# Mixer attention: the probabilities-times-V product moved one unit later, with a new PSUM layout for the turned probabilities

A Trainium2 kernel in raw Bass, reviewed for correctness before it was run.

## The reference

~~~python
import jax
import jax.numpy as jnp
from jax import lax
import numpy as np
D_MODEL = 1024
BATCH = 1
SEQ = 256
DEPTH = 2
HEAD_DIM = 64
DIL_PATTERNS = ((128, 1), (512, 4), (2048, 16))
DIL_HEADS_PER_GROUP = 4
DIL_HEADS = len(DIL_PATTERNS) * DIL_HEADS_PER_GROUP
DIL_QBLOCK = 64
NA_HEADS = 8
GRID_W = 64
NA_ROWS_MAX = 8
NA_COLS = 16
NA_QCOLS = 16
D_FF = 2816
ROPE_THETA = 10000.0
RMS_EPS = 1e-6
NEG_INF = -1e30
DIL_QKV = 3 * DIL_HEADS * HEAD_DIM
NA_QKV = 3 * NA_HEADS * HEAD_DIM
IN_WIDTH = DIL_QKV + NA_QKV + 2 * D_MODEL
kernel_name = 'hybrid_dilated_neighbourhood_macaron'
def rms_norm(x, g):
    x32 = x.astype(jnp.float32)
    y = x32 * lax.rsqrt(jnp.mean(x32 * x32, axis=-1, keepdims=True) + RMS_EPS)
    return (y * g.astype(jnp.float32)).astype(x.dtype)
def swiglu(x, w_up, w_down):
    gate, up = jnp.split(x @ w_up, 2, axis=-1)
    return (jax.nn.silu(gate) * up) @ w_down
def rotary(t, pos):
    half = HEAD_DIM // 2
    inv_freq = ROPE_THETA ** (-jnp.arange(half, dtype=jnp.float32) / half)
    ang = pos.astype(jnp.float32)[:, None] * inv_freq[None, :]
    cos = jnp.cos(ang).astype(t.dtype)
    sin = jnp.sin(ang).astype(t.dtype)
    t1, t2 = t[..., :half], t[..., half:]
    return jnp.concatenate([t1 * cos - t2 * sin, t2 * cos + t1 * sin], axis=-1)
def dilated_window_attention(q, k, v, dilation, half):
    b, g, s, hd = q.shape
    sub_len = s // dilation
    bq = min(DIL_QBLOCK, sub_len)
    nb = -(-sub_len // bq)
    padded = nb * bq
    nk = bq + 2 * half
    def to_sub(t):
        return t.reshape(b, g, sub_len, dilation, hd).transpose(0, 1, 3, 2, 4)
    qs = jnp.pad(to_sub(q), ((0, 0), (0, 0), (0, 0), (0, padded - sub_len), (0, 0)))
    qs = qs.reshape(b, g, dilation, nb, bq, hd)
    key_idx = np.arange(nb)[:, None] * bq + np.arange(nk)[None, :]
    kpad = ((0, 0), (0, 0), (0, 0), (half, padded - sub_len + half), (0, 0))
    ks = jnp.pad(to_sub(k), kpad)[:, :, :, key_idx]
    vs = jnp.pad(to_sub(v), kpad)[:, :, :, key_idx]
    q_pos = np.arange(nb)[:, None] * bq + np.arange(bq)[None, :]
    k_pos = key_idx - half
    rel = k_pos[:, None, :] - q_pos[:, :, None]
    valid = (np.abs(rel) <= half) & (k_pos[:, None, :] >= 0) & (k_pos[:, None, :] < sub_len)
    scores = jnp.einsum('bgrnqd,bgrnkd->bgrnqk', qs, ks).astype(jnp.float32) * (hd ** -0.5)
    scores = jnp.where(valid, scores, NEG_INF)
    m = jnp.max(scores, axis=-1, keepdims=True)
    p = jnp.exp(scores - m)
    den = jnp.sum(p, axis=-1)
    o = jnp.einsum('bgrnqk,bgrnkd->bgrnqd', p.astype(v.dtype), vs).astype(jnp.float32) / den[..., None]
    lse = m[..., 0] + jnp.log(den)
    o = o.reshape(b, g, dilation, padded, hd)[:, :, :, :sub_len]
    o = o.transpose(0, 1, 3, 2, 4).reshape(b, g, s, hd)
    lse = lse.reshape(b, g, dilation, padded)[..., :sub_len].transpose(0, 1, 3, 2).reshape(b, g, s)
    return o, lse
def neighbourhood_attention(q, k, v, rel_bias):
    b, nh, s, hd = q.shape
    rows = s // GRID_W
    kr = min(NA_ROWS_MAX, rows)
    n_cb = GRID_W // NA_QCOLS
    kcw = 2 * NA_QCOLS
    q_cols = np.arange(GRID_W).reshape(n_cb, NA_QCOLS)
    key_cols = (np.clip(np.arange(n_cb) * NA_QCOLS - NA_QCOLS // 2, 0, GRID_W - kcw)[:, None]
                + np.arange(kcw)[None, :])
    win_lo = np.clip(q_cols - NA_COLS // 2, 0, GRID_W - NA_COLS)
    col_valid = ((key_cols[:, None, :] >= win_lo[:, :, None])
                 & (key_cols[:, None, :] < win_lo[:, :, None] + NA_COLS))
    col_idx = np.clip(key_cols[:, None, :] - q_cols[:, :, None] + NA_COLS - 1, 0, 2 * NA_COLS - 2)
    row_ids = np.arange(rows)
    row_lo = np.clip(row_ids - kr // 2, 0, rows - kr)
    row_idx = row_lo[:, None] + np.arange(kr)[None, :] - row_ids[:, None] + NA_ROWS_MAX - 1
    bias = rel_bias.astype(jnp.float32)[:, row_idx][..., col_idx]
    bias = jnp.where(col_valid[:, :, None, :], bias.transpose(1, 0, 3, 4, 2, 5), NEG_INF)
    kg = k.reshape(b, nh, rows, GRID_W, hd)
    vg = v.reshape(b, nh, rows, GRID_W, hd)
    q_rows = q.reshape(b, nh, rows, n_cb, NA_QCOLS, hd).transpose(2, 0, 1, 3, 4, 5)
    scale = hd ** -0.5
    def one_row(args):
        q_r, lo, bias_r = args
        k_r = lax.dynamic_slice_in_dim(kg, lo, kr, axis=2)[:, :, :, key_cols]
        v_r = lax.dynamic_slice_in_dim(vg, lo, kr, axis=2)[:, :, :, key_cols]
        sc = jnp.einsum('bhcqd,bhrckd->bhcqrk', q_r, k_r).astype(jnp.float32) * scale + bias_r
        p = jax.nn.softmax(sc.reshape(b, nh, n_cb, NA_QCOLS, kr * kcw), axis=-1).reshape(sc.shape)
        return jnp.einsum('bhcqrk,bhrckd->bhcqd', p.astype(v.dtype), v_r)
    out = lax.map(one_row, (q_rows, jnp.asarray(row_lo, dtype=jnp.int32), bias))
    return out.reshape(rows, b, nh, GRID_W, hd).transpose(1, 2, 0, 3, 4).reshape(b, nh, s, hd)
def hybrid_mixer(h, w_in, rel_bias, w_branch_a, w_branch_b, w_out, pos):
    b, s, _ = h.shape
    proj = h @ w_in
    a_qkv = proj[..., :DIL_QKV]
    b_qkv = proj[..., DIL_QKV:DIL_QKV + NA_QKV]
    gate_a, gate_b = jnp.split(jax.nn.sigmoid(proj[..., DIL_QKV + NA_QKV:]), 2, axis=-1)
    def heads(t, n):
        return t.reshape(b, s, n, HEAD_DIM).transpose(0, 2, 1, 3)
    qa, ka, va = (heads(t, DIL_HEADS) for t in jnp.split(a_qkv, 3, axis=-1))
    qa, ka = rotary(qa, pos), rotary(ka, pos)
    outs, lses = [], []
    for gi, (window, dilation) in enumerate(DIL_PATTERNS):
        grp = slice(gi * DIL_HEADS_PER_GROUP, (gi + 1) * DIL_HEADS_PER_GROUP)
        o, lse = dilated_window_attention(qa[:, grp], ka[:, grp], va[:, grp], dilation, (window // 2) // dilation)
        outs.append(o)
        lses.append(lse)
    mix_w = jax.nn.softmax(jnp.stack(lses), axis=0)
    ya = jnp.sum(mix_w[..., None] * jnp.stack(outs), axis=0).astype(h.dtype)
    ya = ya.transpose(0, 2, 1, 3).reshape(b, s, DIL_HEADS_PER_GROUP * HEAD_DIM)
    qb, kb, vb = (heads(t, NA_HEADS) for t in jnp.split(b_qkv, 3, axis=-1))
    yb = neighbourhood_attention(qb, kb, vb, rel_bias)
    yb = yb.transpose(0, 2, 1, 3).reshape(b, s, NA_HEADS * HEAD_DIM)
    merged = gate_a * (ya @ w_branch_a) + gate_b * (yb @ w_branch_b)
    return merged @ w_out
def setup_inputs(seed: int = 0) -> dict:
    key = jax.random.key(seed)
    ks = jax.random.split(key, 14)
    f32 = jnp.float32
    def normal(k, shape, scale):
        return jax.random.normal(k, shape, f32) * scale
    def gain(k, shape):
        return 1.0 + 0.05 * jax.random.normal(k, shape, f32)
    return {
        'x': normal(ks[0], (BATCH, SEQ, D_MODEL), 1.0),
        'ffn1_norm': gain(ks[1], (DEPTH, D_MODEL)),
        'ffn1_w_up': normal(ks[2], (DEPTH, D_MODEL, 2 * D_FF), D_MODEL ** -0.5),
        'ffn1_w_down': normal(ks[3], (DEPTH, D_FF, D_MODEL), D_FF ** -0.5),
        'mix_norm': gain(ks[4], (DEPTH, D_MODEL)),
        'w_in': normal(ks[5], (DEPTH, D_MODEL, IN_WIDTH), D_MODEL ** -0.5),
        'na_rel_bias': normal(ks[6], (DEPTH, NA_HEADS, 2 * NA_ROWS_MAX - 1, 2 * NA_COLS - 1), 0.1),
        'w_branch_a': normal(ks[7], (DEPTH, DIL_HEADS_PER_GROUP * HEAD_DIM, D_MODEL), (DIL_HEADS_PER_GROUP * HEAD_DIM) ** -0.5),
        'w_branch_b': normal(ks[8], (DEPTH, NA_HEADS * HEAD_DIM, D_MODEL), (NA_HEADS * HEAD_DIM) ** -0.5),
        'w_out': normal(ks[9], (DEPTH, D_MODEL, D_MODEL), D_MODEL ** -0.5),
        'ffn2_norm': gain(ks[10], (DEPTH, D_MODEL)),
        'ffn2_w_up': normal(ks[11], (DEPTH, D_MODEL, 2 * D_FF), D_MODEL ** -0.5),
        'ffn2_w_down': normal(ks[12], (DEPTH, D_FF, D_MODEL), D_FF ** -0.5),
        'final_norm': gain(ks[13], (D_MODEL,)),
    }
def reference(x, ffn1_norm, ffn1_w_up, ffn1_w_down, mix_norm, w_in, na_rel_bias, w_branch_a,
              w_branch_b, w_out, ffn2_norm, ffn2_w_up, ffn2_w_down, final_norm):
    pos = jnp.arange(x.shape[1])
    for l in range(DEPTH):
        x = x + 0.5 * swiglu(rms_norm(x, ffn1_norm[l]), ffn1_w_up[l], ffn1_w_down[l])
        x = x + hybrid_mixer(rms_norm(x, mix_norm[l]), w_in[l], na_rel_bias[l], w_branch_a[l],
                             w_branch_b[l], w_out[l], pos)
        x = x + 0.5 * swiglu(rms_norm(x, ffn2_norm[l]), ffn2_w_up[l], ffn2_w_down[l])
    return rms_norm(x, final_norm)
_drawn_inputs = setup_inputs
def setup_inputs(seed=0):
    import zlib
    import numpy as np
    out = dict(_drawn_inputs(seed))
    spreads = {}
    factors = {'mix_norm': 3.63, 'na_rel_bias': 3.984}
    for name, (base, spread) in spreads.items():
        noise = np.random.default_rng([zlib.crc32(name.encode()), seed]).standard_normal(out[name].shape)
        drawn = base * np.exp(spread * noise) if base else spread * noise
        out[name] = jnp.asarray(drawn.astype(out[name].dtype))
    for name, factor in factors.items():
        out[name] = (out[name] * factor).astype(out[name].dtype)
    return out
~~~

## The kernel before

This version passed the check below.

Parts that the change does not touch are left out, as marked.

~~~python
from contextlib import ExitStack
import concourse.bass as bass
import numpy as np
from concourse import mybir
ALU = mybir.AluOpType
ACT = mybir.ActivationFunctionType
F32 = mybir.dt.float32
F32R = mybir.dt.float32r
BF16 = mybir.dt.bfloat16
P = 128
SEQ = 256
TT = SEQ // P
D = 1024
KT = D // P
DEPTH = 2
D_FF = 2816
HD = 64
HALF = HD // 2
DIL_PATTERNS = ((128, 1), (512, 4), (2048, 16))
GROUPS = len(DIL_PATTERNS)
GROUP_HEADS = 4
DIL_HEADS = GROUPS * GROUP_HEADS
NA_HEADS = 8
HEADS = DIL_HEADS + NA_HEADS
GRID_W = 64
NA_COLS = 16
REL_ROWS, REL_COLS = 15, 31
DIL_W = DIL_HEADS * HD
STRIDE = DIL_PATTERNS[1][1]
RUN = SEQ // STRIDE
assert all(d % STRIDE == 0 for _, d in DIL_PATTERNS[1:]) and P % RUN == 0
NA_W = NA_HEADS * HD
NA_AT = 3 * DIL_W
GATE_AT = NA_AT + 3 * NA_W
EPS = 1e-6
NEG_INF = -1e30
NB = 512
GAP = 1920
UNIT = 2048
RING = 3
FC = 256
CHUNKS = D_FF // FC
F_UNITS = 3 * CHUNKS
M_UNITS = 30
L_UNITS = 2 * F_UNITS + M_UNITS
F1_AT, M_AT, F2_AT = 0, F_UNITS, F_UNITS + M_UNITS
assert F_UNITS % RING == 0 and M_UNITS % RING == 0
PHASES = 3
PAIRS = HEADS // 2
DIL_PAIRS = DIL_HEADS // 2
NA_BLOCKS = GRID_W // NA_COLS
NA_KCOLS = 2 * NA_COLS
ROWS_N = SEQ // GRID_W
NA_KEYS = ROWS_N * NA_KCOLS
NA_Q = SEQ // NA_BLOCKS
REL_SPAN = 2 * ROWS_N - 1
STRIP = (REL_SPAN - 1) * REL_COLS + NA_KCOLS + NA_COLS
NA_KINDS = 3
KIND = (0, 1, 1, 2)
assert NA_COLS * NA_HEADS == P and NA_KEYS == P and 2 * NA_Q == P and NA_BLOCKS == 2 * TT
V_AT, VC_AT, NQ_AT, G_AT, BA_AT, BB_AT, O_AT = 6, 8, 9, 15, 23, 24, 26
PROJ_CHUNKS = 12
QK_CHUNKS = (0, 1, 2, 5, 6)
Y_AT = 22
C_MASK = 0
C_BLOCK = C_MASK + TT * SEQ
C_NAMASK = C_BLOCK + (GROUPS - 1) * P
C_COS = C_NAMASK + GRID_W
C_SIN = C_COS + TT * HALF
C_IDENT = C_SIN + TT * HALF
C_ALL = C_IDENT + P
def chunk_steps(i):
    if i < 4:
        return (2 * i, 2 * i + 1)
    if i == 4:
        return (VC_AT,)
    return (NQ_AT + 2 * (i - 5), NQ_AT + 2 * (i - 5) + 1)
def step_chunk(m):
    for i in range(PROJ_CHUNKS):
        if m in chunk_steps(i):
            return i, chunk_steps(i).index(m)
    return None, 0
def pair_step(p):
    return NQ_AT + p if p < DIL_PAIRS else G_AT + 1 + p - DIL_PAIRS
def step_pair(m):
    for p in range(PAIRS):
        if pair_step(p) == m:
            return p
    return None
def build(nc, x_in, gains, w_up, w_down, w_in, rel_bias, w_a, w_b, w_out, consts, out):
    bias_rows = nc.dram_tensor("bias_rows", [DEPTH, P, NA_HEADS, TT, NA_KEYS], F32, kind="Internal").ap()
    bias_strips = nc.dram_tensor("bias_strips", [DEPTH, P, STRIP], F32, kind="Internal").ap()
    bias_kinds = nc.dram_tensor("bias_kinds", [P, NA_KINDS, DEPTH, REL_SPAN * NA_KCOLS], F32, kind="Internal").ap()
    v_rows = nc.dram_tensor("v_rows", [DEPTH, SEQ, NA_W], F32, kind="Internal").ap()
    with ExitStack() as ctx:
        def sb(name, shape, dt=F32):
            return ctx.enter_context(nc.sbuf_tensor(name, shape, dt))
        def sem(name):
            return ctx.enter_context(nc.semaphore(name))
# ... lines 100 to 105 left out
        a_both = sb("a_both", [P, KT, 2, SEQ], F32R)
        qT = sb("qT", [P, PAIRS, SEQ])
        kT = sb("kT", [P, PAIRS, SEQ])
        v = sb("v", [P, TT, DIL_W])
        v_near = sb("v_near", [P, NA_BLOCKS, NA_W])
# ... lines 111 to 115 left out
        probs = sb("probs", [P, 2, TT, SEQ])
        probsT = sb("probsT", [P, 2, TT, SEQ])
        o_dil = sb("o_dil", [P, DIL_HEADS, TT, HD])
        y = sb("y", [P, TT, GROUP_HEADS * HD + NA_W])
        yT_hi = sb("yT_hi", [P, 6, SEQ], F32R)
        yT_lo = sb("yT_lo", [P, 6, SEQ], F32R)
        top = sb("top", [P, HEADS, TT])
        neg_top = sb("neg_top", [P, HEADS, TT])
        den = sb("den", [P, HEADS, TT])
        rden = sb("rden", [P, 2, TT])
        mix = sb("mix", [P, 5, GROUP_HEADS * TT])
# ... lines 127 to 145 left out
        u_low, u_sum, tanh_u, v_low = (blocks(flat_gates, 4 + i) for i in range(4))
        flat_probsT = probsT[:, :, :, :].rearrange("p a t k -> p (a t k)")
        hT, half_rstd_rows = blocks(flat_probsT, 0), flat_probsT[:, NB:NB + SEQ]
        last_hT_hi, last_hT_lo = yT_hi[:, 0:2, :], yT_lo[:, 0:2, :]
# ... lines 150 to 157 left out
        sin = cst[:, C_SIN:C_IDENT].rearrange("p (t d) -> p t d", t=TT)
        ident = cst[:, C_IDENT:C_ALL]
        mean_sq4, rstd, half_rstd, half_rstd2, minus_half, eps4 = (stat[:, i, :] for i in range(6))
        half_sums = stat[:, 6:8, :]
        banks = [ctx.enter_context(nc.psum_tensor(f"banks{i}", [P, 2, NB], F32)) for i in range(4)]
        bank = [banks[i // 2][:, i % 2, :] for i in range(8)]
        U_BANKS, V_BANKS = banks[0], banks[1]
        TR = (2, 3, 4, 6)
        ROWS = 7
        ACC = ((4, 5), (6, 7))
        PROJ = ((0, 1), (4, 5))
        SC = (6, 7)
        PT, OB = (2, 3), 3
        YT = (6, 7, 2)
        BANK_A = ((0, 1), (6, 7))
        BANK_B = ((4, 2), (5, 3))
        MT = (0, 1)
        x_loaded = [sem(f"x_loaded{g}") for g in range(4)]
        ident_loaded = sem("ident_loaded")
        warm_set = sem("warm_set")
        consts_loaded = sem("consts_loaded")
        gain_loaded = sem("gain_loaded")
        gain_rows_loaded = sem("gain_rows_loaded")
        gain_turned = sem("gain_turned")
        gainT_ready = sem("gainT_ready")
# ... lines 183 to 231 left out
        exp_done = sem("exp_done")
        probsT_done = sem("probsT_done")
        probsT_read = sem("probsT_read")
        pv_done = sem("pv_done")
        rden_done = sem("rden_done")
        o_read = sem("o_read")
        mix_chain = sem("mix_chain")
        mix_exp_in = sem("mix_exp_in")
# ... lines 240 to 258 left out
        GROUP_END = ((0, 0), (0, 1), (1, 0), (1, 1))
        LAST = DEPTH * PHASES
        def groups(ph):
            return GROUP_END if ph == LAST else GROUP4
        def residues(rows):
            return rows.rearrange("(j r) d -> r j d", r=STRIDE)
        def stream_part(tile, r):
            at = r * RUN % P
            return tile[at:at + RUN, r * RUN // P, :]
        def yT_parts(yT, j):
            src = bank[YT[j]][:, :].rearrange("p (f s) -> p f s", f=2)
            if j == 0:
                return [(yT[:, 0:2, :], src)]
            return [(by_residue(yT[:, 2 * j + f, :]), by_block(src[:, f, :])) for f in range(2)]
        def keys(h):
            return SEQ if h < GROUP_HEADS else P
        def first_key_col(c):
            return min(max(c * NA_COLS - NA_COLS // 2, 0), GRID_W - NA_KCOLS)
        def by_block(flat):
            return flat.rearrange("p (c g s) -> p g c s", c=NA_BLOCKS, s=NA_COLS // STRIDE)
        def by_residue(flat):
            return flat.rearrange("p (g c s) -> p g c s", c=NA_BLOCKS, s=NA_COLS // STRIDE)
        def unit_used(eng, l, at, u, c=None):
            n = l * L_UNITS + at + u + 1 + RING
            eng.wait_ge(split_free, n if c is None else n + c * 3)
        def load_x(eng, g):
            t, n = GROUP4[g]
            runs = x[:, t, n * NB:(n + 1) * NB]
            for i in range(P // RUN):
# ... lines 288 to 406 left out
        def _(pool):
# ... lines 408 to 442 left out
            for i in range(NA_KINDS):
                part = kinds[:, i, :, :, :].rearrange("p l d k -> p (l d) k")
                more = na_mask[:, i, :].unsqueeze(1).to_broadcast([P, DEPTH * REL_SPAN, NA_KCOLS])
                pool.tensor_tensor(part, part, more, ALU.add).then_inc(kinds_masked, 1)
            pool.wait_ge(kinds_masked, NA_KINDS)
            pool.dma_start(bias_kinds.rearrange("p i l y -> p (i l y)"),
# ... lines 449 to 463 left out
            for l in range(DEPTH):
# ... lines 465 to 472 left out
                pool.wait_ge(mix_ready, l + 1)
                pool.wait_ge(o_read, l * PAIRS + DIL_PAIRS)
                oh = o_dil[:, :, :, :].rearrange("p h t d -> p (h t) d")
                wts = mix_d[:, :, :].rearrange("p g j -> p (g j)").unsqueeze(2).to_broadcast([P, DIL_HEADS * TT, HD])
# ... lines 477 to 490 left out
        def _(act):
            act.dma_start(ident, consts[:, C_IDENT:C_ALL]).then_inc(ident_loaded, 16)
            act.dma_start(gain_rows[0:DEPTH * PHASES * KT, :],
                          gains[0:LAST, :].rearrange("g (k p) -> (g k) p", p=P)).then_inc(gain_rows_loaded, 16)
            load_x(act, 1)
            def hi(l, at, u, c=None):
                slot = (at + u) % RING
                n = l * L_UNITS + at + u
# ... lines 499 to 588 left out
            def mixer(l):
                ph = l * PHASES + 1
                input_begin(l, ph, M_AT)
                for m in range(M_UNITS):
# ... lines 593 to 596 left out
                    i, _ = step_chunk(m - 1)
                    if i is not None and chunk_steps(i)[-1] == m - 1:
                        if 1 <= i < GROUPS or i == 5:
                            act.wait_ge(rope_done, (l * GROUPS + min(i, GROUPS)) * 2)
                        if i in (6, 7):
                            act.wait_ge(qkT_done, l * 5 + i - 2)
                        for t in range(TT):
# ... lines 604 to 620 left out
                            act.activation(dst, src[:, 0:w], ACT.Copy, scale=rstd[:, t:t + 1]).then_inc(proj_read, 1)
                    p = step_pair(m)
                    if p is not None:
                        for hh in range(2):
                            h = 2 * p + hh
                            act.wait_ge(neg_top_done, l * HEADS + h + 1)
                            for t in range(TT):
                                part = probs[:, hh, t, 0:keys(h)]
                                e = act.activation(part, part, ACT.Exp,
                                                   bias=neg_top[:, h, t:t + 1], accum_out=den[:, h, t:t + 1])
                            e.then_inc(exp_done, 1)
                    for j, i in enumerate(QK_CHUNKS):
                        if m == chunk_steps(i)[-1] + 2:
                            act.wait_ge(qkT_done, l * 5 + j + 1)
                            for s in range(2):
                                ft = bank[PROJ[i % 2][s]][:, :].rearrange("p (f s) -> p f s", f=2)
                                if i < GROUPS:
                                    dst = (qT, kT)[s][:, 2 * i:2 * i + 2, :]
                                else:
                                    at = DIL_PAIRS + 2 * s
                                    dst = (qT, kT)[i - 5][:, at:at + 2, :]
                                is_q = (i < GROUPS and s == 0) or i == 5
                                if i == 5:
                                    for f in range(2):
                                        turned = act.activation(by_block(dst[:, f, :]), by_residue(ft[:, f, :]), ACT.Copy,
                                                                scale=HD ** -0.5)
                                    turned.then_inc(qkT_read, 1)
                                    continue
                                act.activation(dst, ft, ACT.Copy, scale=HD ** -0.5 if is_q else 1.0).then_inc(qkT_read, 1)
                    if m == pair_step(DIL_PAIRS - 1) + 1:
                        act.wait_ge(mix_exp_in, l + 1)
                        act.activation(mix_e[:, :, :], mix_d[:, :, :], ACT.Exp).then_inc(mix_exp, 1)
                    if m == Y_AT:
                        for j in range(3):
                            act.wait_ge(yT_done, l * 3 + j + 1)
                            for dst, src in yT_parts(yT_hi, j):
                                half = act.activation(dst, src, ACT.Copy)
                            half.then_inc(yT_hi_done, 1)
                    if m == O_AT - 1:
                        for g, (t, n) in enumerate(GROUP4):
                            act.wait_ge(mT_done, l * 4 + g + 1)
                            act.activation(a_hi[:, 4 * n:4 * n + 4, t * P:(t + 1) * P],
                                           bank[MT[g % 2]][:, :].rearrange("p (k s) -> p k s", k=4),
                                           ACT.Copy).then_inc(mT_hi, 1)
            def first_quarter_hi(q):
                act.wait_ge((first_arrived, part_arrived[0])[q], 16)
                part = slice(q * NB, (q + 1) * NB)
                act.activation(w_hi[0][:, part], raw[0][:, part], ACT.Copy).then_inc(part_hi, 1)
            def first_hi(a, h):
                act.wait_ge(part_arrived[2 * a + h], 32)
# ... lines 671 to 701 left out
        def _(dve):
            dve.memset(warm[:, :], 0.0).then_inc(warm_set, 1)
            for i in range(2 * RING):
                dve.memset(credits[:, i:i + 1], 0.0).then_inc((lo_done, split_free)[i % 2], 1)
            def lo(l, at, u, c=None):
                slot = (at + u) % RING
                n = l * L_UNITS + at + u
                if c is not None:
                    n = n + c * 3
                dve.wait_ge(hi_done, n + 1)
                dve.tensor_tensor(w_lo[slot][:, :], raw[slot][:, :], w_hi[slot][:, :].bitcast(F32),
                                  ALU.subtract).then_inc(lo_done, 1)
            def update(l, ph, end, g):
# ... lines 715 to 717 left out
                else:
                    unit_used(dve, l, end, -1)
                part = x[:, t, n * NB:(n + 1) * NB]
                factor = 0.5 if (ph - 1) % PHASES == 1 else half_rstd[:, t:t + 1]
                dve.scalar_tensor_tensor(part, bank[ACC[t][n]][:, :], factor, part, ALU.mult, ALU.add).then_inc(x_updated, 1)
            def scaled(g):
                t, n = groups(LAST)[g]
# ... lines 725 to 748 left out
            def end_groups(l):
                dve.wait_ge(gain_loaded, 16)
                for t in range(TT):
# ... lines 752 to 759 left out
                    dve.wait_ge(xg_ready, 2 * t + 2)
                    dve.tensor_scalar(xg[:, t, :], xg[:, t, :], rstd[:, t:t + 1], None, ALU.mult).then_inc(result_ready, 1)
            def next_lo(l, f, at):
                if f == 0 or l < DEPTH - 1:
# ... lines 764 to 819 left out
                turned = qk_rot.rearrange("p t (h s d) -> p t h s d", h=8, s=2)
                c = cos.unsqueeze(2).to_broadcast([P, TT, 8, HALF])
                s = sin.unsqueeze(2).to_broadcast([P, TT, 8, HALF])
                dve.wait_ge(proj_read, l * 16 + 2 * i + 2)
                if i >= 1:
                    dve.wait_ge(qkT_done, l * 5 + i)
                for j, (half, turn) in enumerate(((0, c), (1, s), (1, c), (0, s))):
                    dve.tensor_tensor(rope_tmp[:, j], heads[:, :, :, half, :], turn, ALU.mult).then_inc(rope_part, 1)
                for half, op in ((0, ALU.subtract), (1, ALU.add)):
                    dve.wait_ge(rope_part, l * 12 + 4 * i + 2 * half + 2)
                    dve.tensor_tensor(turned[:, :, :, half, :], rope_tmp[:, 2 * half], rope_tmp[:, 2 * half + 1],
                                      op).then_inc(rope_done, 1)
            def probs_turned(l, h):
                dve.wait_ge(probsT_done, l * HEADS + h + 1)
                if h >= 2:
                    dve.wait_ge(pv_done, l * HEADS + h - 1)
                kts = keys(h) // P
                dve.tensor_copy(probsT[:, h % 2, 0:kts, :],
                                bank[PT[h % 2]][:, 0:kts * SEQ].rearrange("p (k q) -> p k q", k=kts)).then_inc(probsT_read, 1)
            def masked(l, h):
                hh = h % 2
                dve.wait_ge(scores_done, l * HEADS + h + 1)
                if h >= 2:
                    dve.wait_ge(probsT_done, l * HEADS + h - 1)
                dve.memset(wait_carrier[:, :], 0.0)
                for t in range(TT):
                    sc = bank[SC[hh]][:, t * SEQ:t * SEQ + keys(h)]
                    to = probs[:, hh, t, 0:keys(h)]
                    if h < GROUP_HEADS:
                        more = near_mask[:, t, :]
                    elif h < DIL_HEADS:
# ... lines 851 to 856 left out
                r.then_inc(scores_read, 1)
                dve.wait_ge(scores_read, l * HEADS + h + 1)
                dve.tensor_scalar(neg_top[:, h, :], top[:, h, :], -1.0, None, ALU.mult).then_inc(neg_top_done, 1)
            def products_read(l, p):
                src = bank[OB][:, 0:2 * TT * HD].rearrange("p (h t d) -> p h t d", h=2, t=TT)
                if p < DIL_PAIRS:
                    dve.wait_ge(pv_done, l * HEADS + 2 * p + 2)
                    dve.tensor_copy(o_dil[:, 2 * p:2 * p + 2, :, :], src).then_inc(o_read, 1)
                    return
                j = p - DIL_PAIRS
                dve.reciprocal(rden[:, :, :], den[:, 2 * p:2 * p + 2, :]).then_inc(rden_done, 1)
                dve.wait_ge(rden_done, l * (PAIRS - DIL_PAIRS) + j + 1)
                dve.wait_ge(pv_done, l * HEADS + 2 * p + 2)
                at = GROUP_HEADS * HD + 2 * j * HD
                dst = y[:, :, at:at + 2 * HD].rearrange("p t (h d) -> p h t d", h=2)
                dve.tensor_tensor(dst, src, rden[:, :, :].unsqueeze(3).to_broadcast([P, 2, TT, HD]),
                                  ALU.mult).then_inc(o_read, 1)
            def mix_weights(l):
                n = [0]
# ... lines 876 to 894 left out
            def merge(l):
                dve.wait_ge(a_read, l * 4 + 4)
                for g, (t, n) in enumerate(GROUP4):
# ... lines 898 to 904 left out
                                             bank[BANK_B[t][n]][:, :], ALU.add, ALU.mult).then_inc(b_read, 1)
                    if g >= 2:
                        merged_lo(l, g - 2)
                    dve.wait_ge(b_read, l * 4 + g + 1)
                    part = merged[:, t, n * NB:(n + 1) * NB]
                    dve.tensor_tensor(part, part, from_b, ALU.add).then_inc(merged_done, 1)
            def mixer(l):
                ph = l * PHASES + 1
                input_groups(l, ph, M_AT)
                dve.wait_ge(consts_loaded, 16)
                for m in range(M_UNITS):
                    p = step_pair(m)
                    before = step_pair(m - 1)
                    for hh in range(2):
                        if before is not None:
                            probs_turned(l, 2 * before + hh)
                    for hh in range(2):
                        if p is not None:
                            if p == DIL_PAIRS and hh == 0:
                                dve.wait_ge(bias_loaded, (l + 1) * 16)
                            masked(l, 2 * p + hh)
                    if m == O_AT - 1:
                        merge(l)
                    if 0 < m < M_UNITS - 1:
                        lo(l, M_AT, m + 2)
                    if m == O_AT - 1:
                        merged_lo(l, 2)
                        merged_lo(l, 3)
                    if m in (2, 4, 6):
                        rope(l, m // 2 - 1)
                    if before is not None:
                        products_read(l, before)
                    if before == DIL_PAIRS - 1:
                        mix_weights(l)
                    if m == Y_AT:
                        for j in range(3):
                            dve.wait_ge(yT_hi_done, l * 3 + j + 1)
                            for (dst, src), (upper, _) in zip(yT_parts(yT_lo, j), yT_parts(yT_hi, j)):
                                half = dve.tensor_tensor(dst, src, upper.bitcast(F32), ALU.subtract)
                            half.then_inc(yT_lo_done, 1)
                    if m == BA_AT:
                        dve.wait_ge(gates_done, l * 8 + 8)
                        for g, (t, n) in enumerate(GROUP4):
                            if g < 3:
                                dve.wait_ge(a_done, l * 3 + g + 1)
# ... lines 950 to 960 left out
            def first_quarter_lo(q):
                dve.wait_ge(part_hi, q + 1)
                part = slice(q * NB, (q + 1) * NB)
                dve.tensor_tensor(w_lo[0][:, part], raw[0][:, part], w_hi[0][:, part].bitcast(F32),
                                  ALU.subtract).then_inc(part_lo, 1)
            def first_lo(a, h):
                part = slice(h * D, (h + 1) * D)
                if h == 0:
                    dve.wait_ge(part_hi, 3)
                else:
                    dve.wait_ge(hi_done, a + 1)
                half = dve.tensor_tensor(w_lo[a][:, part], raw[a][:, part], w_hi[a][:, part].bitcast(F32), ALU.subtract)
                half.then_inc(part_lo if h == 0 else lo_done, 1)
            dve.wait_ge(gain_turned, 1)
# ... lines 975 to 991 left out
        def _(pe):
            def product(dst, s_hi, s_lo, m_hi, m_lo, start, stop):
                pe.matmul(dst, s_hi, m_hi, start=start, stop=False)
                pe.matmul(dst, s_hi, m_lo, start=False, stop=False)
                return pe.matmul(dst, s_lo, m_hi, start=False, stop=stop)
            def split_ready(l, at, u, c=None):
                n = l * L_UNITS + at + u
                if c is not None:
                    n = n + c * 3
                pe.wait_ge(lo_done, n + 1 + RING)
            def cols(slot, t, a, dst, start, stop, js=range(4), nk=4):
                w = UNIT // nk
                for j in js:
                    k = nk * a + j
                    mm = product(dst[:, 0:w], a_hi[:, k, t * P:(t + 1) * P], a_lo[:, k, t * P:(t + 1) * P],
                                 w_hi[slot][:, j * w:(j + 1) * w], w_lo[slot][:, j * w:(j + 1) * w],
                                 start and j == 0, stop and j == nk - 1)
                return mm
            def rows(slot, s_hi, s_lo, k0, t, n, dst, start, stop):
# ... lines 1011 to 1018 left out
            def input_transposes(ph, g):
                t, n = GROUP4[g]
                x_ready(pe, ph, g)
                for j in range(4):
                    c = n * NB + j * P
                    tr = pe.transpose(bank[TR[g]][:, j * P:(j + 1) * P], x[:, t, c:c + P], ident)
                tr.then_inc(xT_done, 1)
            def input_products(l, ph, at, part):
                for a in range(2):
                    split_ready(l, at, a)
                    for t in range(TT):
# ... lines 1030 to 1033 left out
                        part(a, t, (2, 3))
            def up(slot, pair, ks, between=None, blocks=(0, 1)):
                for b in blocks:
                    if b == 1 and between is not None:
# ... lines 1038 to 1048 left out
            FIRST, SECOND = range(0, KT // 2), range(KT // 2, KT)
            def turn_rows(l, ph):
                pe.wait_ge(rstd_ready, ph + 1)
                for t in range(TT):
                    tr = pe.transpose(bank[ROWS][:, t * P:(t + 1) * P], half_rstd[:, t:t + 1].to_broadcast([P, P]), ident)
                tr.then_inc(rows_turned, 1)
            def first_products(l, ph, at):
                if ph == 0:
# ... lines 1057 to 1127 left out
            def qk_transposes(l, j, i):
# ... lines 1129 to 1134 left out
                for f in range(4):
                    for t in range(TT):
                        at = (f % 2) * SEQ + t * P
                        tr = pe.transpose(bank[PROJ[i % 2][f // 2]][:, at:at + P], src[:, t, f * P:(f + 1) * P], ident)
                tr.then_inc(qkT_done, 1)
            def scores(l, p):
                if p >= DIL_PAIRS:
                    for c in range(NA_BLOCKS):
                        t, b = c // 2, c % 2
                        s0 = first_key_col(c) // STRIDE
                        for hh in range(2):
                            rows_ = slice(hh * HD, (hh + 1) * HD)
                            near = kT[rows_, p, :].rearrange("p (g s) -> p g s", s=RUN // ROWS_N)
                            mm = pe.matmul(bank[SC[hh]][b * NA_Q:(b + 1) * NA_Q, t * SEQ:t * SEQ + NA_KEYS],
                                           qT[rows_, p, c * NA_Q:(c + 1) * NA_Q],
                                           near[:, :, s0:s0 + NA_KCOLS // STRIDE], start=True, stop=True)
# ... lines 1151 to 1153 left out
                for t in range(TT):
                    for hh in range(2):
                        h = 2 * p + hh
                        rows_ = slice(hh * HD, (hh + 1) * HD)
                        k0 = t * P if keys(h) == P else 0
                        mm = pe.matmul(bank[SC[hh]][:, t * SEQ:t * SEQ + keys(h)], qT[rows_, p, t * P:(t + 1) * P],
                                       kT[rows_, p, k0:k0 + keys(h)], start=True, stop=True)
                        if t == TT - 1:
                            mm.then_inc(scores_done, 1)
            def turn_probs(l, h):
                pe.wait_ge(exp_done, l * HEADS + h + 1)
                if h >= 2:
                    pe.wait_ge(probsT_read, l * HEADS + h - 1)
                if h % 2 == 1 and h >= 2:
                    pe.wait_ge(o_read, l * PAIRS + h // 2)
                for k in range(keys(h) // P):
                    for t in range(TT):
                        part = probs[:, h % 2, t, k * P:(k + 1) * P]
                        tr = pe.transpose(bank[PT[h % 2]][:, k * SEQ + t * P:k * SEQ + (t + 1) * P], part, ident)
                tr.then_inc(probsT_done, 1)
            def times_v(l, h):
                p, hh = h // 2, h % 2
                if hh == 0:
                    pe.wait_ge(probsT_read, l * HEADS + h + 2)
                    if p < DIL_PAIRS:
                        pe.wait_ge(proj_read, l * 16 + 10)
                    else:
                        pe.wait_ge(v_near_loaded, (l + 1) * 16 * NA_BLOCKS)
                if p >= DIL_PAIRS:
                    d0 = (h - DIL_HEADS) * HD
                    for c in range(NA_BLOCKS):
                        t, b = c // 2, c % 2
                        at = (hh * TT + t) * HD
                        mm = pe.matmul(bank[OB][b * NA_Q:(b + 1) * NA_Q, at:at + HD],
                                       probsT[:, hh, 0, c * NA_Q:(c + 1) * NA_Q], v_near[:, c, d0:d0 + HD],
                                       start=True, stop=True)
                    mm.then_inc(pv_done, 1)
                    return
                for t in range(TT):
                    kts = range(TT) if keys(h) == SEQ else (t,)
                    at = (hh * TT + t) * HD
                    for k in kts:
                        for b in range(2):
                            q0 = t * P + b * NA_Q
                            mm = pe.matmul(bank[OB][b * NA_Q:(b + 1) * NA_Q, at:at + HD], probsT[:, hh, k - kts[0], q0:q0 + NA_Q],
                                           v[:, k, h * HD:(h + 1) * HD], start=k == kts[0], stop=k == kts[-1])
                mm.then_inc(pv_done, 1)
            def mixer(l):
                ph = l * PHASES + 1
# ... lines 1203 to 1210 left out
                def merged_transposes(g):
                    t, n = GROUP4[g]
                    pe.wait_ge(merged_done, l * 4 + g + 1)
                    if g >= 2:
                        pe.wait_ge(mT_lo, l * 4 + g - 1)
                    for j in range(4):
                        c = n * NB + j * P
                        tr = pe.transpose(bank[MT[g % 2]][:, j * P:(j + 1) * P], merged[:, t, c:c + P], ident)
                    tr.then_inc(mT_done, 1)
                input_products(l, ph, M_AT, first_chunk)
                for m in range(2, O_AT):
                    slot = (M_AT + m) % RING
                    p, before = step_pair(m), step_pair(m - 1)
                    if m == Y_AT:
                        pe.wait_ge(y_dil_done, l + 1)
                        pe.wait_ge(o_read, l * PAIRS + PAIRS)
                        for j in range(3):
                            for f in range(2):
                                for t in range(TT):
                                    at = f * SEQ + t * P
                                    c = (2 * j + f) * P
                                    tr = pe.transpose(bank[YT[j]][:, at:at + P], y[:, t, c:c + P], ident)
                            tr.then_inc(yT_done, 1)
                    i, a = step_chunk(m)
                    if i is not None:
                        if a == 0 and i >= 2:
                            if i - 2 in QK_CHUNKS:
                                pe.wait_ge(qkT_read, l * 10 + 2 * QK_CHUNKS.index(i - 2) + 2)
# ... lines 1239 to 1245 left out
                        for t in range(TT):
                            if t == 1:
                                for j, turned in enumerate(QK_CHUNKS):
                                    if m == chunk_steps(turned)[-1] + 2:
                                        qk_transposes(l, j, turned)
                            for q in range(2):
                                js = range(q * nk // 2, (q + 1) * nk // 2)
                                mm = cols(slot, t, a, bank[PROJ[i % 2][t]], a == 0, last, js, nk)
                                if q == 1 and t == 1:
                                    mm.then_inc(split_free, 1)
                                elif q == 1 and last:
                                    mm.then_inc(proj_done, 1)
                                if (t, q) == (0, 0):
                                    if p is not None:
                                        pe.wait_ge(qkT_read, l * 10 + (2 * (p // 2) + 2 if p < DIL_PAIRS else 10))
                                        if p >= 1:
                                            pe.wait_ge(scores_read, l * HEADS + 2 * p)
                                        scores(l, p)
                                    if before is not None:
                                        turn_probs(l, 2 * before)
                                        turn_probs(l, 2 * before + 1)
                                if (t, q) == (1, 0) and before is not None:
                                    times_v(l, 2 * before)
                                    times_v(l, 2 * before + 1)
                    elif m == BA_AT:
                        split_ready(l, M_AT, m)
                        pe.wait_ge(yT_lo_done, l * 3 + 3)
                        pe.wait_ge(gates_done, l * 8 + 6)
                        for g, (t, n) in enumerate(GROUP4):
                            mm = rows(slot, yT_hi, yT_lo, 0, t, n, bank[BANK_A[t][n]], True, True)
                            mm.then_inc(a_done if g < 3 else split_free, 1)
                    else:
                        split_ready(l, M_AT, m)
                        if m == BB_AT:
                            pe.wait_ge(gates_done, l * 8 + 8)
                        last = m == BB_AT + 1
                        for g, (t, n) in enumerate(GROUP4):
                            if last and g == 3:
                                merged_transposes(0)
                            mm = rows(slot, yT_hi, yT_lo, 2 * (m - BB_AT) + 2, t, n, bank[BANK_B[t][n]], not last, last)
                            if g == 3:
                                mm.then_inc(split_free, 1)
# ... lines 1288 to 1293 left out
                for j in range(2):
                    split_ready(l, M_AT, O_AT + j)
                    for g in (0, 2, 1, 3) if j == 0 else range(4):
                        t, n = GROUP4[g]
                        if j == 0 and n == 0:
                            pe.wait_ge(mT_lo, l * 4 + t + 1)
                        mm = group(j, g, j == 0, False)
# ... lines 1301 to 1319 left out
            pe.wait_ge(gain_rows_loaded, 16)
            pe.transpose(bank[5][:, 0:LAST * KT], gain_rows[0:LAST * KT, :], ident[0:LAST * KT, 0:LAST * KT]).then_inc(gain_turned, 1)
            input_transposes(0, 0)
            for l in range(DEPTH):
# ... lines 1324 to 1326 left out
_INS = ["ffn1_w_up", "ffn1_w_down", "ffn2_w_up", "ffn2_w_down", "w_in", "na_rel_bias", "w_branch_a", "w_branch_b", "w_out"]
def _constants():
    pos = np.arange(SEQ).reshape(RUN, STRIDE).T.reshape(-1)
    rel = pos[None, :] - pos[:, None]
    parts = []
    for g, (window, dilation) in enumerate(DIL_PATTERNS):
# ... lines 1333 to 1337 left out
        else:
            assert mask[:P, P:].max() == mask[P:, :P].max() == NEG_INF and (mask[:P, :P] == mask[P:, P:]).all()
            parts.append(mask[:P, :P])
    qc = np.arange(P) % GRID_W
    low = np.clip(qc - NA_COLS // 2, 0, GRID_W - NA_COLS)[:, None]
    kc = np.arange(GRID_W)[None, :]
    parts.append(np.where((kc >= low) & (kc < low + NA_COLS), 0.0, NEG_INF).astype(np.float32))
# ... lines 1345 to 1350 left out
def kernel(**inputs):
# ... lines 1352 to 1359 left out
    ap = {name: nc.dram_tensor(f"{name}_dram", a.shape, F32, kind="ExternalInput").ap() for name, a in arrays.items()}
    out = nc.dram_tensor("out_dram", (SEQ, D), F32, kind="ExternalOutput").ap()
# ... lines 1362 to 1366 left out
~~~

## The change

The change takes the wait on freshly turned probabilities out of the tensor engine's path. For pairs 1 to 8, `times_v` now runs one unit later, at the head of the next step, so the vector engine has a whole unit in which to evacuate the transposes. Pairs with 128 keys put both heads' transposes into bank 2, so one copy evacuates both, and bank 3 is left to the products. Pairs 0 and 9 keep the old timing, and the mixing weights and their exponential move one step later to match.

~~~diff
--- before.py
+++ after.py
@@ -81,8 +81,11 @@
             return i, chunk_steps(i).index(m)
     return None, 0
 def pair_step(p):
     return NQ_AT + p if p < DIL_PAIRS else G_AT + 1 + p - DIL_PAIRS
+def late_pair(m):
+    p = step_pair(m - 2)
+    return None if p in (0, PAIRS - 1) else p
 def step_pair(m):
     for p in range(PAIRS):
         if pair_step(p) == m:
             return p
@@ -166,9 +169,9 @@
         ROWS = 7
         ACC = ((4, 5), (6, 7))
         PROJ = ((0, 1), (4, 5))
         SC = (6, 7)
-        PT, OB = (2, 3), 3
+        PT, OB = 2, 3
         YT = (6, 7, 2)
         BANK_A = ((0, 1), (6, 7))
         BANK_B = ((4, 2), (5, 3))
         MT = (0, 1)
@@ -271,8 +274,12 @@
                 return [(yT[:, 0:2, :], src)]
             return [(by_residue(yT[:, 2 * j + f, :]), by_block(src[:, f, :])) for f in range(2)]
         def keys(h):
             return SEQ if h < GROUP_HEADS else P
+        def turned_bank(h):
+            if keys(h) == SEQ:
+                return bank[PT + h % 2][:, 0:SEQ * TT]
+            return bank[PT][:, h % 2 * SEQ:(h % 2 + 1) * SEQ]
         def first_key_col(c):
             return min(max(c * NA_COLS - NA_COLS // 2, 0), GRID_W - NA_KCOLS)
         def by_block(flat):
             return flat.rearrange("p (c g s) -> p g c s", c=NA_BLOCKS, s=NA_COLS // STRIDE)
@@ -646,9 +653,9 @@
                                                                 scale=HD ** -0.5)
                                     turned.then_inc(qkT_read, 1)
                                     continue
                                 act.activation(dst, ft, ACT.Copy, scale=HD ** -0.5 if is_q else 1.0).then_inc(qkT_read, 1)
-                    if m == pair_step(DIL_PAIRS - 1) + 1:
+                    if m == pair_step(DIL_PAIRS - 1) + 2:
                         act.wait_ge(mix_exp_in, l + 1)
                         act.activation(mix_e[:, :, :], mix_d[:, :, :], ACT.Exp).then_inc(mix_exp, 1)
                     if m == Y_AT:
                         for j in range(3):
@@ -828,15 +835,21 @@
                 for half, op in ((0, ALU.subtract), (1, ALU.add)):
                     dve.wait_ge(rope_part, l * 12 + 4 * i + 2 * half + 2)
                     dve.tensor_tensor(turned[:, :, :, half, :], rope_tmp[:, 2 * half], rope_tmp[:, 2 * half + 1],
                                       op).then_inc(rope_done, 1)
-            def probs_turned(l, h):
-                dve.wait_ge(probsT_done, l * HEADS + h + 1)
-                if h >= 2:
-                    dve.wait_ge(pv_done, l * HEADS + h - 1)
-                kts = keys(h) // P
-                dve.tensor_copy(probsT[:, h % 2, 0:kts, :],
-                                bank[PT[h % 2]][:, 0:kts * SEQ].rearrange("p (k q) -> p k q", k=kts)).then_inc(probsT_read, 1)
+            def probs_turned(l, p):
+                h = 2 * p
+                if keys(h) == SEQ:
+                    for hh in range(2):
+                        dve.wait_ge(probsT_done, l * HEADS + h + hh + 1)
+                        if p >= 1:
+                            dve.wait_ge(pv_done, l * HEADS + h + hh - 1)
+                        dve.tensor_copy(probsT[:, hh, :, :],
+                                        turned_bank(h + hh).rearrange("p (k q) -> p k q", k=TT)).then_inc(probsT_read, 1)
+                    return
+                dve.wait_ge(probsT_done, l * HEADS + h + 2)
+                dve.wait_ge(pv_done, l * HEADS + h)
+                dve.tensor_copy(probsT[:, :, 0, :], bank[PT][:, :].rearrange("p (h q) -> p h q", h=2)).then_inc(probsT_read, 2)
             def masked(l, h):
                 hh = h % 2
                 dve.wait_ge(scores_done, l * HEADS + h + 1)
                 if h >= 2:
@@ -913,17 +926,18 @@
                 input_groups(l, ph, M_AT)
                 dve.wait_ge(consts_loaded, 16)
                 for m in range(M_UNITS):
                     p = step_pair(m)
-                    before = step_pair(m - 1)
-                    for hh in range(2):
-                        if before is not None:
-                            probs_turned(l, 2 * before + hh)
+                    before, late = step_pair(m - 1), late_pair(m)
+                    if before is not None:
+                        probs_turned(l, before)
                     for hh in range(2):
                         if p is not None:
                             if p == DIL_PAIRS and hh == 0:
                                 dve.wait_ge(bias_loaded, (l + 1) * 16)
                             masked(l, 2 * p + hh)
+                    if late is not None:
+                        products_read(l, late)
                     if m == O_AT - 1:
                         merge(l)
                     if 0 < m < M_UNITS - 1:
                         lo(l, M_AT, m + 2)
@@ -931,11 +945,11 @@
                         merged_lo(l, 2)
                         merged_lo(l, 3)
                     if m in (2, 4, 6):
                         rope(l, m // 2 - 1)
-                    if before is not None:
+                    if before in (0, PAIRS - 1):
                         products_read(l, before)
-                    if before == DIL_PAIRS - 1:
+                    if late == DIL_PAIRS - 1:
                         mix_weights(l)
                     if m == Y_AT:
                         for j in range(3):
                             dve.wait_ge(yT_hi_done, l * 3 + j + 1)
@@ -1162,20 +1176,22 @@
                             mm.then_inc(scores_done, 1)
             def turn_probs(l, h):
                 pe.wait_ge(exp_done, l * HEADS + h + 1)
                 if h >= 2:
-                    pe.wait_ge(probsT_read, l * HEADS + h - 1)
-                if h % 2 == 1 and h >= 2:
-                    pe.wait_ge(o_read, l * PAIRS + h // 2)
+                    pe.wait_ge(probsT_read, l * HEADS + h // 2 * 2)
+                if h == 3:
+                    pe.wait_ge(o_read, l * PAIRS + 1)
                 for k in range(keys(h) // P):
                     for t in range(TT):
                         part = probs[:, h % 2, t, k * P:(k + 1) * P]
-                        tr = pe.transpose(bank[PT[h % 2]][:, k * SEQ + t * P:k * SEQ + (t + 1) * P], part, ident)
+                        tr = pe.transpose(turned_bank(h)[:, k * SEQ + t * P:k * SEQ + (t + 1) * P], part, ident)
                 tr.then_inc(probsT_done, 1)
             def times_v(l, h):
                 p, hh = h // 2, h % 2
                 if hh == 0:
                     pe.wait_ge(probsT_read, l * HEADS + h + 2)
+                    if p >= 1:
+                        pe.wait_ge(o_read, l * PAIRS + p)
                     if p < DIL_PAIRS:
                         pe.wait_ge(proj_read, l * 16 + 10)
                     else:
                         pe.wait_ge(v_near_loaded, (l + 1) * 16 * NA_BLOCKS)
@@ -1219,9 +1235,9 @@
                     tr.then_inc(mT_done, 1)
                 input_products(l, ph, M_AT, first_chunk)
                 for m in range(2, O_AT):
                     slot = (M_AT + m) % RING
-                    p, before = step_pair(m), step_pair(m - 1)
+                    p, before, late = step_pair(m), step_pair(m - 1), late_pair(m)
                     if m == Y_AT:
                         pe.wait_ge(y_dil_done, l + 1)
                         pe.wait_ge(o_read, l * PAIRS + PAIRS)
                         for j in range(3):
@@ -1255,17 +1271,20 @@
                                     mm.then_inc(split_free, 1)
                                 elif q == 1 and last:
                                     mm.then_inc(proj_done, 1)
                                 if (t, q) == (0, 0):
+                                    if late is not None:
+                                        times_v(l, 2 * late)
+                                        times_v(l, 2 * late + 1)
                                     if p is not None:
                                         pe.wait_ge(qkT_read, l * 10 + (2 * (p // 2) + 2 if p < DIL_PAIRS else 10))
                                         if p >= 1:
                                             pe.wait_ge(scores_read, l * HEADS + 2 * p)
                                         scores(l, p)
                                     if before is not None:
                                         turn_probs(l, 2 * before)
                                         turn_probs(l, 2 * before + 1)
-                                if (t, q) == (1, 0) and before is not None:
+                                if (t, q) == (1, 0) and before in (0, PAIRS - 1):
                                     times_v(l, 2 * before)
                                     times_v(l, 2 * before + 1)
                     elif m == BA_AT:
                         split_ready(l, M_AT, m)
~~~

## The check

The check is the build for the chip, then a run in the instruction-level simulator with its race detector on. The run must end, and the outputs must be finite and agree with the reference within bounds. The ways it can end:

A. it passes
B. a data race: two accesses to the same memory (SBUF, PSUM or DRAM) that nothing orders, a PSUM bank conflict among them
C. a semaphore race: a wait that different increments can meet, or an increment or clear that is not ordered with a wait and can change what the wait sees
D. deadlock or hang: instructions wait on each other for ever, whether the build finds the cycle, the simulator stops, or the run times out
E. NaN or inf turns up in an output or on the way
F. wrong values: finite, but they differ from the reference by more than the check allows
G. a read of memory that was never written or still holds another tile's data, or an access out of bounds
H. the build refuses the kernel: no space, an operand or instruction that the hardware rules do not allow, or a check of the builder such as low-precision accumulation
I. the chip stops the program with an error

## The review, before the run

**Schedule.** `pair_step` gives pairs 0–5 at m=9–14 and pairs 6–9 at m=16–19. `late_pair` therefore yields pairs 1–5 at m=12–16 and pairs 6–8 at m=18–20. `before in (0, PAIRS - 1)` covers pair 0 at m=10 and pair 9 at m=20. Each pair gets exactly one `times_v` and one `products_read`, in ascending order. Every step from 9 to 22 has a chunk, so no late call is skipped. `None` passes through both tests harmlessly.

**Bank 3 (OB, and odd heads of pairs 0 and 1).**
- `turn_probs(1)` writes it, the copy reads it, and `times_v(0)` waits for `probsT_read` ≥ 2.
- `turn_probs(3)` waits for `o_read` ≥ 1, so pair 0's products have left the bank.
- `times_v(2)` waits for `probsT_read` ≥ 4 and `o_read` ≥ 1.
- From there, `pe.wait_ge(o_read, l * PAIRS + p)` guards each overwrite of the products.

No PE write can meet a DVE read in this bank.

**Bank 2.** For p ≥ 2 the single copy waits for `probsT_done` ≥ 2p+2, so both halves are written. The next pair's transposes wait for `probsT_read` ≥ `h // 2 * 2`, so neither head starts before that copy ends. `YT[2]` reuses the bank at m=22, after `o_read` reaches 10.

**probsT.** The joint copy waits for `pv_done` ≥ 2p, so the previous pair's matmuls have finished reading. Pair 1 waits for 1 and then 2, one per slot. The shapes agree: `probsT[:, :, 0, :]` and the rearranged bank are both [128, 2, 256], and `times_v` reads index 0 for every 128-key head.

**Counts.** Per layer `probsT_read` rises by 4×1 + 8×2 = 20, `pv_done` by 20 and `o_read` by 10. The `l * HEADS` and `l * PAIRS` bases still hold in layer 1.

**Deadlock.**
- At m=12, PE runs `times_v(2)` and `times_v(3)`, which need DVE work from m=10 and m=11. It then runs `scores(3)` and the pair 2 transposes. DVE's `probs_turned(2)` waits only on those.
- At m=20, PE runs `times_v` for pair 8, then the pair 9 transposes. DVE copies pair 9 and reads pair 8's products (`o_read` = 9). PE's `times_v` for pair 9 can then start. There is no cycle.
- At m=16, ACT runs pair 6's exponentials before `mix_exp_in`. DVE runs `masked` for pair 6 before `mix_weights`, so the two agree.
- The `bias_loaded` wait now precedes `mix_weights`. This would hang if that load followed `mix_ready` on its queue. The issuing lines are not shown, but a prefetched bias is the natural arrangement.

**den.** The reciprocal has no wait of its own on `exp_done`. The earlier `probs_turned` wait on `probsT_done` covers it.

**rden.** At m=20, pair 8's multiply reads `rden`, then `lo` runs, then pair 9's `reciprocal` overwrites it. The old path ordered this through `o_read`, `turn_probs` and `probsT_done`. Now only DVE program order remains, because the `pv_done` wait comes after the reciprocal. This is a write after a read on an in-order engine, with a 2048-wide operation between. The Trainium skill's page "VectorE: DVE Perf Modes" reports stale data for same-engine read-after-write, which is the other direction. A strict detector could still object.

**Least trusted.** `.then_inc(probsT_read, 2)` is the only visible compute increment above 1. The Trainium skill's main guide says compute semaphores go up by 1, and the `credits` loop spends six memsets of 1 each where two larger increments would do. If the builder or code generation accepts only 1, this line is refused. If it is accepted, the arithmetic is right, since no wait needs the odd value in between.

**Numerics.** The operands, matmul order inside a head and accumulation flags are unchanged.

Chances: A 64%, B 10%, C 3%, D 6%, E 1%, F 3%, G 1%, H 11%, I 1%.

Forecast: A.

## The result

The version failed with a data race.

~~~text
RaceCondition: Single-core race (core 0)
WRITE(rden) without proper synchronization with prior op READ(rden) which is DVE instruction #338, but this WRITE is only synchronized with DVE instructions through #337.
Prior Instruction I-2712 : DVE TensorTensor wait:S[pv_done]>=18 out=[dt.float32@y_set+512:[[1536, 128], [64, 2], [768, 2], [1, 64]]] in=[dt.float32@banks1_set+512:[[1024, 128], [1, 256]], dt.float32@rden_set:[[4, 128], [1, 4], [0, 64]]] op=AluOpType.mult  update:S[o_read]++1
Current Instruction I-2715 : DVE Reciprocal out=[dt.float32@rden_set:[[4, 128], [1, 4]]] in=[dt.float32@den_set+36:[[40, 128], [1, 4]]]  update:S[rden_done]++1
~~~

## The repair

A later version passed the same check. Against the failing version:

~~~diff
--- before.py
+++ after.py
@@ -871,18 +871,19 @@
                 dve.wait_ge(scores_read, l * HEADS + h + 1)
                 dve.tensor_scalar(neg_top[:, h, :], top[:, h, :], -1.0, None, ALU.mult).then_inc(neg_top_done, 1)
             def products_read(l, p):
                 src = bank[OB][:, 0:2 * TT * HD].rearrange("p (h t d) -> p h t d", h=2, t=TT)
                 if p < DIL_PAIRS:
                     dve.wait_ge(pv_done, l * HEADS + 2 * p + 2)
                     dve.tensor_copy(o_dil[:, 2 * p:2 * p + 2, :, :], src).then_inc(o_read, 1)
                     return
                 j = p - DIL_PAIRS
+                dve.wait_ge(o_read, l * PAIRS + p)
                 dve.reciprocal(rden[:, :, :], den[:, 2 * p:2 * p + 2, :]).then_inc(rden_done, 1)
                 dve.wait_ge(rden_done, l * (PAIRS - DIL_PAIRS) + j + 1)
                 dve.wait_ge(pv_done, l * HEADS + 2 * p + 2)
                 at = GROUP_HEADS * HD + 2 * j * HD
                 dst = y[:, :, at:at + 2 * HD].rearrange("p t (h d) -> p h t d", h=2)
                 dve.tensor_tensor(dst, src, rden[:, :, :].unsqueeze(3).to_broadcast([P, 2, TT, HD]),
                                   ALU.mult).then_inc(o_read, 1)
             def mix_weights(l):
                 n = [0]
~~~

## Why

**The two instructions.** The tool gives enough numbers to place both.
- The read waits for `pv_done` ≥ 18 = `l * HEADS + 2 * p + 2`, so l = 0 and p = 8. Its output offset 512 is `GROUP_HEADS * HD + 2 * j * HD` with j = 2.
- The write reads `den` at offset 36 = 2p × `TT`, so p = 9.

Pair 9's `dve.reciprocal(rden[:, :, :], ...)` overwrites the single `rden` buffer. No semaphore path orders it after pair 8's multiply, which reads `rden`.

**How the old order worked.** `turn_probs` held `if h % 2 == 1 and h >= 2:` with a wait on `o_read`. For h = 19 that was `o_read` ≥ 9, which pair 8's multiply raises. The transposes then raised `probsT_done` to 20. DVE waited for that in `probs_turned` before pair 9's `products_read`. The guard was written for bank 3, and it protected `rden` as a side effect.

**How it was lost.** The change keeps that wait only for `h == 3` and moves the `o_read` wait into `times_v`. The path back to DVE is now `pv_done`. Within pair 9's `products_read`, the `pv_done` ≥ 20 wait stands after the reciprocal.

At m = 20 the DVE order is:
1. `probs_turned(9)`, which waits for `probsT_done` ≥ 20 and `pv_done` ≥ 18
2. `products_read(8)`
3. `lo`
4. `products_read(9)`

The waits of step 1 precede pair 8's multiply, so they cannot cover it. The wait in step 2 on `rden_done` covers pair 8's reciprocal, which fits the tool's "through #337" if the reciprocal is #337; that number is an inference, while the tool itself numbers the multiply #338. The `hi_done` wait in `lo` does not cover the multiply either, as the tool's verdict shows.

**Why only this pair.** At m = 19, `probs_turned(8)` waits for `pv_done` ≥ 16. PE raises that in `times_v` for pair 7, which waited for `o_read` ≥ 7, that is pair 6's multiply. Pair 7's reciprocal follows, so it is ordered. The same holds for pair 8 against pair 7 at m = 20. Pairs 8 and 9 are the only two whose `products_read` calls fall in one step, with no `probs_turned` between.

**The repair.** Its one line, `dve.wait_ge(o_read, l * PAIRS + p)`, stands before the reciprocal. For p = 9 it asks for 9, a value only pair 8's multiply can supply, since `products_read` raises `o_read` by one per pair. That is a real completion edge from the read to the write, so it cures the race. It adds no deadlock, because its increment is earlier on the same queue, so the wait adds no new dependence on another engine. For pairs 6 to 8 it is harmless. The diff has no other line.

**What else the passing run settles.** The repaired version still has `.then_inc(probsT_read, 2)`, the joint copy and the moved `mix_weights`. None of these was a fault under this check.

**Not settled.** The message reports one race, in layer 0. Layer 1 has the same code and presumably the same race (not run).

## On a chip

Probably only the checker objects: both operations sit on the in-order Vector queue, and the 2048-wide subtraction in `lo` runs between the read and the overwrite. The Trainium skill's "VectorE: DVE Perf Modes" measures same-engine hazards for a read after a write and found one intervening DVE operation enough there. A write after a read is not measured in anything shown, so this is inference.

## The review in hindsight

The review found the cause and chose another letter. Its paragraph on `rden` names m=20, pair 8's multiply, `lo` and pair 9's `reciprocal`. It also gives the lost path through `o_read`, `turn_probs` and `probsT_done`, and says that the `pv_done` wait comes after the reciprocal. That is the tool's finding.

The step that went wrong was the weighing: "This is a write after a read on an in-order engine, with a 2048-wide operation between", followed by "A strict detector could still object." Chip likelihood was put in place of the check's rule, which is that something must order the two accesses. The review assumed without support that program order on one engine might satisfy the detector.

The code argued against that. It makes DVE wait on its own semaphores for `rden_done`, `rope_part`, `scores_read` and `b_read`. Those are reads after writes, but they show that the kernel does not rely on DVE queue order for that direction.

"Least trusted" went to `.then_inc(probsT_read, 2)`, which the repaired version keeps and passes with. One place the review could not close with a line of code was `rden`, and B got 10%.

## What to carry to other kernels

When a wait is moved or narrowed, list every buffer that its transitive path ordered, not only the one it was written for; here a bank guard also protected a small scratch buffer. When two trips of a helper land in the same loop step, check its single-buffered scratch for an overwrite after the previous trip's read. Under this race detector, program order on the Vector engine did not order a write after a read, even with another operation between, so such an overlap on that engine with no semaphore path or explicit drain between should be forecast as a race.
